# A change to a kernel

A Trainium2 kernel in Tile for eight cores. Each change is traced through the code before it is run; then its result is given, and at the end why.

## The inputs

From the reference program:

~~~python
D_MODEL = 2048
BATCH = 1
SEQ = 256
DEPTH = 1
GRID_W = 64
CTX_LEN = 256
EPS = 1e-6
POOL_GROUPS = 4
POOL_WINDOWS = (2, 4, 8, 16)
POOL_W = D_MODEL // 2
POOL_GC = POOL_W // POOL_GROUPS
POOL_OUT = D_MODEL // POOL_GROUPS
FOUR_GROUPS = 4
FOUR_W = D_MODEL // 2
FOUR_GC = FOUR_W // FOUR_GROUPS
D_SSD = D_MODEL
HEAD_DIM = 64
SSD_HEADS = D_SSD // HEAD_DIM
SSD_GROUPS = 4
HEADS_PER_GROUP = SSD_HEADS // SSD_GROUPS
D_STATE = 128
CONV_W = 5
CHUNK = 128
D_FF = ((8 * D_MODEL // 3 + 255) // 256) * 256
XBC = D_SSD + 2 * SSD_GROUPS * D_STATE
SSD_IN = XBC + 2 * SSD_HEADS
Z_OFF = SSD_IN
POOL_OFF = Z_OFF + D_SSD
FOUR_OFF = POOL_OFF + POOL_W
GATE_OFF = FOUR_OFF + FOUR_W
N_IN = GATE_OFF + 3 * D_MODEL
kernel_name = "hybrid_pool_fourier_ssd_prefix_dit"
_drawn_inputs = setup_float32
def setup_float32(seed: int = 0) -> dict:
    key = jax.random.key(0)
    ks = jax.random.split(key, 26)
    f32 = jnp.float32
    nrm = lambda k, shape, s: jax.random.normal(k, shape, f32) * s
    dt0 = jnp.exp(jax.random.uniform(ks[12], (DEPTH, 2, SSD_HEADS), f32, math.log(1e-3), math.log(1e-1)))
    return {
        "x": nrm(ks[0], (BATCH, SEQ, D_MODEL), 1.0),
        "c": nrm(ks[1], (BATCH, D_MODEL), 1.0),
        "ctx": nrm(ks[2], (BATCH, CTX_LEN, D_MODEL), 1.0),
        "c_ctx": nrm(ks[3], (D_MODEL,), 1.0),
        "w_ada": nrm(ks[4], (DEPTH, D_MODEL, 6 * D_MODEL), 0.5 * D_MODEL ** -0.5),
        "b_ada": nrm(ks[5], (DEPTH, 6 * D_MODEL), 0.01),
        "norm_mix_w": 1.0 + nrm(ks[6], (DEPTH, D_MODEL), 0.05),
        "norm_ffn_w": 1.0 + nrm(ks[7], (DEPTH, D_MODEL), 0.05),
        "w_in": nrm(ks[8], (DEPTH, D_MODEL, N_IN), D_MODEL ** -0.5),
        "conv_w": nrm(ks[9], (DEPTH, CONV_W, XBC), CONV_W ** -0.5),
        "conv_b": nrm(ks[10], (DEPTH, XBC), 0.01),
        "a_log": jnp.log(jax.random.uniform(ks[11], (DEPTH, 2, SSD_HEADS), f32, 1.0, 16.0)),
        "dt_bias": dt0 + jnp.log(-jnp.expm1(-dt0)),
        "d_skip": 1.0 + nrm(ks[13], (DEPTH, SSD_HEADS), 0.1),
        "ssd_norm_w": 1.0 + nrm(ks[14], (DEPTH, D_SSD), 0.05),
        "w_ssd_out": nrm(ks[15], (DEPTH, D_SSD, D_MODEL), D_SSD ** -0.5),
        "w_pool": nrm(ks[16], (DEPTH, POOL_GROUPS, POOL_GC, POOL_OUT), POOL_GC ** -0.5),
        "pool_scale": 1.0 + nrm(ks[17], (DEPTH, D_MODEL), 0.05),
        "w_fourier": nrm(ks[18], (DEPTH, FOUR_W, D_MODEL), FOUR_W ** -0.5),
        "w_out": nrm(ks[19], (DEPTH, D_MODEL, D_MODEL), D_MODEL ** -0.5),
        "w_ffn_gate": nrm(ks[20], (DEPTH, D_MODEL, D_FF), D_MODEL ** -0.5),
        "w_ffn_up": nrm(ks[21], (DEPTH, D_MODEL, D_FF), D_MODEL ** -0.5),
        "w_ffn_down": nrm(ks[22], (DEPTH, D_FF, D_MODEL), D_FF ** -0.5),
        "final_norm_w": 1.0 + nrm(ks[23], (D_MODEL,), 0.05),
    }
def setup_float32(seed=0):
    import zlib
    import numpy as np
    out = dict(_drawn_inputs(seed))
    spreads = {}
    factors = {'ctx': 5.477,
     'c_ctx': 5.234,
     'b_ada': 4.558,
     'norm_mix_w': 3.438,
     'norm_ffn_w': 3.723,
     'conv_b': 59.61,
     'd_skip': 200.0,
     'ssd_norm_w': 23.834,
     'pool_scale': 6.794}
    for name, (base, spread) in spreads.items():
        noise = np.random.default_rng([zlib.crc32(name.encode()), seed]).standard_normal(out[name].shape)
        drawn = base * np.exp(spread * noise) if base else spread * noise
        out[name] = __import__('jax').numpy.asarray(drawn.astype(out[name].dtype))
    for name, factor in factors.items():
        out[name] = (out[name] * factor).astype(out[name].dtype)
    return out
def setup_inputs():
    return {k: jnp.asarray(v).astype(jnp.bfloat16) for k, v in setup_float32(0).items()}
~~~

## The kernel

This version passes the check below. Parts that the changes do not touch are left out, as marked.

~~~python
import numpy as np
import ml_dtypes
from concourse import mybir
import concourse.bass as bass
BF = mybir.dt.bfloat16
F32 = mybir.dt.float32
ACT = mybir.ActivationFunctionType
ALU = mybir.AluOpType
ET = mybir.EngineType
RG = [list(range(8))]
EPS = 1e-6
CORE = ("core_a", "core_b", "hbm")
def input_shard_spec():
    return {
        "w_ssd_out": (None, None, CORE),
        "w_fourier": (None, None, CORE),
        "w_out": (None, None, CORE),
        "w_ffn_gate": (None, None, CORE),
        "w_ffn_up": (None, None, CORE),
        "w_ffn_down": (None, CORE, None),
    }
def _box(n, w):
    i = np.arange(n)
    lo = np.clip(i - w // 2, 0, n)
    hi = np.clip(i + (w - w // 2), 0, n)
    m = np.zeros((n, n))
    for r in range(n):
        m[r, lo[r]:hi[r]] = 1.0 / (hi[r] - lo[r])
    return m
def _constants():
    b16 = ml_dtypes.bfloat16
    t = np.arange(128)
    U = (t[:, None] <= t[None, :]).astype(np.float32)
    L = (t[:, None] >= t[None, :]).astype(np.float32)
    tri = np.concatenate([U, np.ones((128, 128), np.float32), L], axis=1).astype(b16)
    a = 2 * np.pi * np.outer(np.arange(256), np.arange(256)) / 256
    C, S = np.cos(a) / 16, np.sin(a) / 16
# ... lines 38 to 48 left out
    selc = np.zeros((128, 8), np.float32)
# ... lines 50 to 52 left out
    return tri, np.eye(128).astype(b16), kc, cc, selc.astype(b16)
def bc(ap, axis, shape):
    return ap.unsqueeze(axis).to_broadcast(shape)
def kernel(tc, ins, outs):
    nc = tc.nc
    PE, V, A, G = nc.tensor, nc.vector, nc.scalar, nc.gpsimd
# ... lines 59 to 63 left out
    grpG = nc.gpsimd.partition_id() // 2
# ... lines 65 to 68 left out
    def after(later, earlier, why):
        tc.add_manual_dep(later.ins, earlier.ins.name, mybir.DependencyInfo(mybir.DependencyClass.Sync, mybir.DependencyReason.DATA), reason=why)
# ... lines 71 to 84 left out
    with tc.tile_pool(name="big", bufs=1) as big, tc.tile_pool(name="sm", bufs=1) as sm, \
            tc.tile_pool(name="ps", bufs=8, space=bass.MemoryType.PSUM) as pp, \
            tc.manual_schedule(engines={ET.PE, ET.SP, ET.DVE, ET.Activation, ET.Pool}):
        def B(name, shape, off, dt=BF):
            return big.tile(shape, dt, name=name, offset=off)
        def T(name, shape, dt=BF, tag=None):
            return sm.tile(shape, dt, name=name, tag=tag or name)
        def PS(name, shape, dt=F32):
            return pp.tile(shape, dt, name=name, tag="bank")
        def mm(o, l, r, start=False, stop=False):
            return PE.matmul(o, l, r, start=start, stop=stop, skip_group_check=True)
# ... lines 96 to 124 left out
        nc.scalar.dma_start(out=rowsA[:], in_=bada[:, bass.ds(pidA * 256, 256)])
        nc.scalar.dma_start(out=rowsN[:], in_=ins["norm_mix_w"][0][bass.ds(pidA * 256, 256)].rearrange("(j p) -> j p", p=128))
        small = []
        def ld(out, in_):
            small.append((out, in_))
        def rowld(r0, vec, off, n):
            ld(rows[r0:r0 + n, :], vec[bass.ds(off, n * 128)].rearrange("(j p) -> j p", p=128))
        brow = T("brow", [1, 288])
        V.memset(brow[0:1, 16:32], 0.0)
        for ct in range(3):
            off = pid * 256 + ct * 128 if ct < 2 else (pid % 2) * 512 + grp * 128 + 2048
            ld(rows[16 + 5 * ct:21 + 5 * ct, :], ins["conv_w"][0][:, bass.ds(off, 128)])
            if ct != 1:
                rowld(36 + ct, ins["conv_b"][0], off, 2 if ct == 0 else 1)
        for i, n in enumerate(("dt_bias", "a_log")):
            ld(brow[0:1, 8 * i:8 * i + 8], ins[n][0][:, bass.ds(pid * 4, 4)].unsqueeze(0))
        ld(brow[0:1, 16:20], ins["d_skip"][0][bass.ds(pid * 4, 4)].unsqueeze(0))
        ld(brow[0:1, 32:288], ins["final_norm_w"][bass.ds(pid * 256, 256)].unsqueeze(0))
        rows2 = T("rows2", [6, 128])
        ld(rows2[0:2, :], ins["ssd_norm_w"][0][bass.ds(pid * 256, 256)].rearrange("(j p) -> j p", p=128))
        ld(rows2[4:6, :], ins["norm_ffn_w"][0][bass.ds(pid * 256, 256)].rearrange("(j p) -> j p", p=128))
        ld(rows2[2:4, :], ins["pool_scale"][0][bass.ds(pid * 256, 256)].rearrange("(j p) -> j p", p=128))
        selc = T("selc", [128, 8])
        ld(selc[:], selc_c[:])
        tri = T("tri", [128, 384])
        ld(tri[:], tri_c[:])
        kc = T("kc", [128, 2, 512], tag="cs4")
        cc_ = T("cc", [128, 2, 256], tag="cc")
        def load2(o, i, n=2):
            load(o, i)
            for _ in range(n):
                if small:
                    a, b = small.pop(0)
                    nc.sync.dma_start(out=a, in_=b)
        kp = lambda ap: ap.rearrange("(k p) n -> p k n", p=128)
        pk = lambda ap: ap.rearrange("(p k) n -> p k n", p=128)
        win = kp(ins["w_in"][0])
        wada = pk(ins["w_ada"][0])
        for tt in range(2):
            load(own[32 * tt:32 * tt + 32, :], ins["x" if tt == 0 else "ctx"][0][bass.ds(pid * 32, 32), :])
        for ch in (1, 0):
            for h in range(2):
                load2(ada1[:, 8 * h:8 * h + 8, ch * 256:(ch + 1) * 256], wada[:, 8 * h:8 * h + 8, bass.ds(ch * 2048 + pid * 256, 256)], 2 * (ch == 0))
        load2(w1[:, 0:8, 0:256], win[:, 0:8, bass.ds(pid * 256, 256)], 4)
        ones_r = T("ones_r", [1, 128])
        V.memset(ones_r[:], 1.0)
# ... lines 171 to 175 left out
        G.memset(e8[:], float(np.e))
        class Exchange:
            def __init__(self, *dsts):
                self.cm = tc.collective(replica_groups=RG, shared_outs=list(dsts), sems=len(dsts))
                self.cc = self.cm.__enter__()
                self.n = 0
                self.open = []
            def send(self, dst, src, pattern="R p f -> S p R f", how="repeat"):
                sem = self.cc.sems[self.n]
                self.n += 1
                self.open.append((sem, self.cc.remote_dma_broadcast_einops(dst, src, remote_sem=sem, **{how: pattern}), dst))
            def wait(self, n=1):
                for _ in range(n):
                    sem, inc, dst = self.open.pop(0)
                    self.cc.wait_inc(sem, inc, acquire=[dst])
            def close(self):
                self.cm.__exit__(None, None, None)
        def hilo(dst, src):
            V.tensor_copy(dst[:, 0:2], src)
            return V.tensor_tensor(dst[:, 2:4], src, dst[:, 0:2], ALU.subtract)
        adag = T("adag", [128, 8, 8], F32)
        xa = Exchange(xg[0][:], adag[:], xg[1][:], cg[:])
        cs = T("cs", [128, 16, 2])
        ss = T("ss", [64, 2], F32)
# ... lines 200 to 208 left out
        for h in range(2):
            V.tensor_scalar(own[:, h * 1024:(h + 1) * 1024], own[:, h * 1024:(h + 1) * 1024], rst[:], float(np.sqrt(2048.0)), ALU.mult, ALU.mult)
            for k in range(8 * h, 8 * h + 8):
                PE.transpose(tp[:, k, :], own[:, k * 128:(k + 1) * 128], ident[0:64, 0:64])
            A.copy(xs_[h][:].rearrange("p (k t) -> p k t", k=8), tp[:, 8 * h:8 * h + 8, 0:32])
        V.tensor_copy(cs_[:].rearrange("p (k t) -> p k t", k=16), tp[:, :, 32:64])
        xa.send(xg[0][:], xs_[0][:])
        colpA = PS("colpA", [128, 14], BF)
        for j in range(2):
# ... lines 218 to 220 left out
        V.tensor_copy(colsA[:], colpA[:])
        bada_col = lambda ch: colsA[:, 0:12].rearrange("p (j c) -> p c j", c=6)[:, ch, :]
        adav = T("adav", [128, 2, 4], F32)
        sc_t = T("sc_t", [128, 2, 2], F32)
        for ch in (1, 0):
            ap1 = PS("ap1", [128, 2, 2])
            for j in range(2):
                for k in range(16):
                    mm(ap1[:, j, :], ada1[:, k, ch * 256 + j * 128:ch * 256 + (j + 1) * 128], cs[:, k, :], start=(j == 0 and k == 0), stop=(k == 15))
            for j in range(2):
                if ch == 1:
                    V.tensor_scalar(sc_t[:, j, :], ap1[:, j, :], bada_col(1)[:, j:j + 1], 1.0, ALU.add, ALU.add)
                    V.tensor_scalar(adav[:, j, 0::2], sc_t[:, j, :], colsA[:, 12 + j:13 + j], None, ALU.mult)
                else:
                    adone = V.tensor_scalar(adav[:, j, 1::2], ap1[:, j, :], bada_col(0)[:, j:j + 1], None, ALU.add)
        xa.send(adag[:], adav[:].rearrange("p j v -> p (j v)"))
        xa.send(xg[1][:], xs_[1][:])
        adat = lambda k, v: adag[:, k // 2, 4 * (k % 2) + v:4 * (k % 2) + v + 1]
        held[:] = [adone]
        load2(w1[:, 8:16, 0:256], win[:, 8:16, bass.ds(pid * 256, 256)], 4)
        load2(w1[:, :, 256:384], win[:, :, bass.ds((pid % 2) * 512 + grp * 128 + 2048, 128)], 9)
        wdt = B("wdt", [128, 16, 2, 32], 130048)
        load2(wdt[:].rearrange("p k d q -> p k (d q)")[:, :, 0:36], win[:, :, bass.ds(pid * 4 + 3072, 36)], 8)
        for _ in range(len(small)):
            a_, b_ = small.pop(0)
            nc.sync.dma_start(out=a_, in_=b_)
        for h in range(2):
            load(wz[:, 8 * h:8 * h + 8, :], win[:, 8 * h:8 * h + 8, bass.ds(pid * 256 + 3136, 256)])
        load(kc[:], kc_c[bass.ds(pid, 1)].rearrange("o p a b -> p (o a) b"))
        load(cc_[:], cc_c[bass.ds(pid, 1)].rearrange("o p a b -> p (o a) b"))
        for h in range(2):
            load(wpf[:, 8 * h:8 * h + 8, :], win[:, 8 * h:8 * h + 8, bass.ds(grp * 256 - (pid % 2) * 1024 + 6208, 256)])
        hT = B("hT", [128, 16, 512], 140288)
        def modulate(c0, v, src, ks, plan):
            for k in ks:
                o, a, b = hT[:, k, c0:c0 + 256].rearrange("p (r t) -> p r t", r=8), adat(k, v), adat(k, v + 1)
                e = plan[k % len(plan)]
                if e == "A":
                    A.activation(o, src(k), ACT.Identity, scale=a, bias=b)
                else:
                    {"V": V, "G": G}[e].tensor_scalar(o, src(k), a, b, ALU.mult, ALU.add)
        xsrc = lambda k: xg[k // 8][:, :, (k % 8) * 32:(k % 8) * 32 + 32]
        csrc = lambda k: cg[:, :, k * 32:k * 32 + 32]
        xa.wait(2)
        modulate(0, 0, xsrc, range(8), "VAVG")
        xa.send(cg[:], cs_[:])
        xa.wait(1)
        modulate(0, 0, xsrc, range(8, 16), "VAVG")
        xa.wait(1)
        xa.close()
        uT = T("uT", [128, 3, 260])
        uTc = T("uTc", [128, 3, 260])
        for u in (uT, uTc):
            G.memset(u[:, :, 0:2], 0.0)
            G.memset(u[:, :, 258:260], 0.0)
        def proj(uo, c0, cts, copy=A.copy):
            n = len(cts)
            p_ = PS("pj", [128, 2, 256])
            for k in range(16):
                for i, ct in enumerate(cts):
                    mm(p_[:, i, :], w1[:, k, ct * 128:(ct + 1) * 128], hT[:, k, c0:c0 + 256], start=(i == 0 and k == 0), stop=(k == 15))
            copy(uo[:, cts[0]:cts[0] + n, 2:258], p_[:, 0:n, :])
        dtp = PS("dtp", [128, 4, 8])
        def dtproj(tts):
            for tt in tts:
                for k in range(16):
                    mm(dtp[:, tt, :], hT[:, k, tt * 128:(tt + 1) * 128], wdt[:, k, :, 0:4], start=(tt == 0 and k == 0), stop=(k == 15))
        colp = PS("colp", [128, 48], BF)
        PE.transpose(colp[:], rows[:], ident[0:48, 0:48])
        cols = T("cols", [128, 48], F32)
        V.tensor_copy(cols[:], colp[:])
        def conv(e, u, ct, i, acc, tmp=None):
            w = lambda tap: cols[:, 16 + 5 * ct + tap:17 + 5 * ct + tap]
            def step(tap):
                src = u[:, i, tap:tap + 256]
                if tap == 0:
                    e.tensor_scalar(acc[:], src, w(0), 0.0, ALU.mult, ALU.add)
                elif tmp is None:
                    e.scalar_tensor_tensor(acc[:], src, w(tap), acc[:], ALU.mult, ALU.add)
                else:
                    e.tensor_scalar(tmp[:], src, w(tap), 0.0, ALU.mult, ALU.add)
                    e.tensor_tensor(acc[:], acc[:], tmp[:], ALU.add)
            return [lambda tap=tap: step(tap) for tap in range(5)]
        def run(*chains):
            for steps in zip(*chains):
                for f in steps:
                    f()
        def silu_col(dst, acc, ct):
            A.activation(dst, acc[:], ACT.Silu, bias=cols[:, 36 + ct:37 + ct])
        def to_rows(dst, src, n):
            p_ = PS("trp", [128, 2, 128 * n], BF)
            for tt in range(2):
                for i in range(n):
                    PE.transpose(p_[:, tt, i * 128:(i + 1) * 128], src[:, i, tt * 128:(tt + 1) * 128], ident[:])
            A.copy(dst[:], p_[:])
        proj(uT, 0, [0, 1])
        bcp = PS("bcp", [128, 288])
        mm(bcp[:], ones_r[:], brow[:], start=True, stop=True)
        brd = T("brd", [128, 288], F32)
        V.tensor_copy(brd[:, 0:20], bcp[:, 0:20])
        modulate(256, 2, csrc, range(16), "VAVG")
        A.activation(brd[:, 32:288], bcp[:, 32:288], ACT.Copy, scale=float(np.sqrt(2048.0)))
        nega = T("nega", [128, 8], F32)
        G.tensor_tensor(nega[:], e8[:], brd[:, 8:16], ALU.pow)
        accx = [B("accx%d" % i, [128, 256], 119808 + 1024 * i, F32) for i in range(2)]
        xsT = B("xsT", [128, 2, 256], 125952)
        run(conv(V, uT, 0, 0, accx[0]), conv(V, uT, 1, 1, accx[1]))
        for i in range(2):
            silu_col(xsT[:, i, :], accx[i], i)
        xs = T("xs", [128, 2, 256], tag="xs")
        xc = T("xc", [128, 2, 256], tag="xc")
        xcT = B("xcT", [128, 2, 256], 132096)
        proj(uTc, 256, [0, 1])
        for i in range(2):
            silu_col(xsT[:, i, :], accx[i], i)
        dtproj((0, 1, 2, 3))
        dtv = T("dtv", [128, 4, 8], F32)
        tmp8 = T("tmp8", [128, 4, 8], F32)
        V.tensor_tensor(dtv[:], dtp[:], bc(brd[:, 0:8], 1, [128, 4, 8]), ALU.add)
        V.scalar_tensor_tensor(tmp8[:], dtv[:], -1.0, dtv[:], ALU.mult, ALU.min)
        A.activation(tmp8[:], tmp8[:], ACT.Exp)
        A.activation(tmp8[:], tmp8[:], ACT.Ln, bias=1.0)
        sel = B("sel", [128, 8, 128], 123904)
        G.tensor_copy(sel[:], bc(selc[:], 2, [128, 8, 128]))
        da2 = [T("da2_%d" % i, [128, 2, 128]) for i in range(2)]
        for t_ in da2:
            G.memset(t_[:], 0.0)
        accc = [B("accc%d" % i, [128, 256], 115712 + 1024 * i, F32) for i in range(2)]
        tmpc = [B("tmpc%d" % i, [128, 256], 117760 + 1024 * i, F32) for i in range(2)]
        proj(uT, 0, [2], V.tensor_copy)
        accB = T("accB", [128, 256], F32)
        accC = T("accC", [128, 256], F32)
        run(conv(V, uT, 2, 2, accB))
        proj(uTc, 256, [2])
        wgs = []
        ada2 = []
        def load_wg(i):
            wgs.append(B("wg%d" % i, [128, 16, 256], 57344 + 8192 * i))
            for h in range(2):
                load(wgs[i][:, 8 * h:8 * h + 8, :], win[:, 8 * h:8 * h + 8, bass.ds(pid * 256 + 7232 + 2048 * i, 256)])
        def load_ada2(i, hold=()):
            t_ = B("ada2_%d" % i, [128, 16, 256], adaS[i])
            ada2.append(t_)
            for h in range(2):
                if h == 1:
                    held.extend(hold)
                load(t_[:, 8 * h:8 * h + 8, :], wada[:, 8 * h:8 * h + 8, bass.ds((3, 4, 2, 5)[i] * 2048 + pid * 256, 256)])
        load_wg(0)
        load_wg(1)
        load_ada2(0)
        load_ada2(1)
        load_wg(2)
        load(wpool[:], ins["w_pool"][0][bass.ds(grp, 1), :, bass.ds((pid % 2) * 256, 256)].rearrange("o (c p) e -> p (o c) e", p=128))
        load(wfour[:, 4:8, :], kp(ins["w_fourier"][0])[:, 4:8, :])
        for h in range(2):
            load(wssd[:, 8 * h:8 * h + 8, :], kp(ins["w_ssd_out"][0])[:, 8 * h:8 * h + 8, :])
        to_rows(xs, xsT, 2)
        V.scalar_tensor_tensor(dtv[:], dtv[:], 0.0, tmp8[:], ALU.max, ALU.add)
        dall = T("dall", [128, 4, 8], F32)
        V.scalar_tensor_tensor(dall[:], dtv[:], -1.0, bc(nega[:], 1, [128, 4, 8]), ALU.mult, ALU.mult)
        for tt in range(2):
            d4 = [t_[:, tt, :].rearrange("p (d h q) -> p d h q", d=2, h=2)[:, :, :, 0:4] for t_ in da2]
            src = bc(dall[:, tt, :].rearrange("p (d q) -> p d q", d=2), 2, [128, 2, 2, 4])
            V.tensor_copy(d4[0], src)
            V.tensor_tensor(d4[1], src, d4[0], ALU.subtract)
        dac = T("dac", [128, 2, 2, 2, 4])
        dsrc = dall[:, 2:4, :].rearrange("p t (d q) -> p t d q", d=2)
        V.tensor_copy(dac[:, :, :, 0, :], dsrc)
        V.tensor_tensor(dac[:, :, :, 1, :], dsrc, dac[:, :, :, 0, :], ALU.subtract)
        own_B = T("own_B", [128, 256])
        own_Bc = T("own_Bc", [128, 256])
        silu_col(own_B[:], accB, 2)
        cX = [f for p in zip(conv(G, uTc, 0, 0, accc[0], tmpc[0]), conv(G, uTc, 1, 1, accc[1], tmpc[1])) for f in p]
        run(cX[:8])
        Bg = B("Bg", [128, 8, 256], 12288)
        Bcg = B("Bcg", [128, 8, 256], 119808)
        xbc = Exchange(Bg[:], Bcg[:])
        xbc.send(Bg[:], own_B[:])
        run(cX[8:])
        zp = PS("zp", [128, 2, 256])
        def zproj(j):
            for k in range(16):
                mm(zp[:, j, :], wz[:, k, j * 128:(j + 1) * 128], hT[:, k, 0:256], start=(j == 0 and k == 0), stop=(k == 15))
        zproj(0)
        rp = PS("rp", [128, 256])
        for i in range(2):
            mm(rp[0:64, :], da2[i][:, 0, 0:64], tri[:, 0:256], start=(i == 0))
            mm(rp[0:64, 128:256], da2[i][:, 1, 0:64], tri[:, 0:128], stop=(i == 1))
        for i in range(2):
            mm(rp[64:128, :], da2[i][:, 1, 64:128], tri[:, 128:384], start=(i == 0))
            mm(rp[64:128, 0:128], da2[i][:, 0, 64:128], tri[:, 256:384], stop=(i == 1))
        R = T("R", [128, 256])
        A.copy(R[:], rp[:])
        cd = PS("cd", [128, 2, 2, 2, 4])
        onesf = tri[:, 128:256]
        c8 = lambda t_, tt, d: t_[:, tt, d].rearrange("p i q -> p (i q)")
        mm(c8(cd, 0, 0), tri[:, 256:384], c8(dac, 0, 0), start=True)
        mm(c8(cd, 0, 0), onesf, c8(dac, 1, 0), stop=True)
        mm(c8(cd, 1, 0), tri[:, 256:384], c8(dac, 1, 0), stop=True)
        mm(c8(cd, 0, 1), tri[:, 0:128], c8(dac, 0, 1), stop=True)
        mm(c8(cd, 1, 1), onesf, c8(dac, 0, 1))
        mm(c8(cd, 1, 1), tri[:, 0:128], c8(dac, 1, 1), stop=True)
        cB = conv(V, uTc, 2, 2, accC)
        run(cB[:3])
        V.tensor_tensor(R[32:64, :], rp[32:64, :], R[32:64, :], ALU.subtract)
        V.tensor_tensor(R[96:128, :], rp[96:128, :], R[96:128, :], ALU.subtract)
        wdec = T("wdec", [128, 2, 8], F32)
        wd4 = wdec[:].rearrange("p t (d q) -> p t d q", d=2)
        V.tensor_tensor(wd4, cd[:, :, :, 0, :], dsrc, ALU.subtract)
        V.tensor_tensor(wd4, cd[:, :, :, 1, :], wd4, ALU.add)
        run(cB[3:])
        bcT = T("bcT", [128, 1, 256])
        silu_col(bcT[:, 0, :], accC, 2)
        for i in range(2):
            silu_col(xcT[:, i, :], accc[i], i)
        zproj(1)
        to_rows(own_Bc[:].rearrange("p (t c) -> p t c", t=2), bcT, 1)
        xbc.send(Bcg[:], own_Bc[:])
        q4 = lambda t_, st: t_[:, st, :].rearrange("p (h q) -> p h q", q=64)
        xd = [B("xd%d" % d, [128, 2, 256], 134144 + 1024 * d) for d in range(2)]
        xw = [B("xw%d" % d, [128, 2, 256], 136192 + 1024 * d) for d in range(2)]
        xk = B("xk", [128, 2, 256], 138240)
        for st in range(2):
            G.tensor_tensor(q4(xk, st), q4(xs, st), bc(brd[:, 16:20], 2, [128, 4, 64]), ALU.mult)
            for d in range(2):
                G.tensor_tensor(q4(xd[d], st), q4(xs, st), bc(dtv[:, st, 4 * d:4 * d + 4], 2, [128, 4, 64]), ALU.mult)
        to_rows(xc, xcT, 2)
        A.activation(wdec[:], wdec[:], ACT.Exp)
        V.tensor_tensor(wdec[:], wdec[:], dtv[:, 2:4, :], ALU.mult)
        BC = T("BC", [128, 2, 256])
        xbc.wait(1)
        G.tensor_copy(BC[:], Bg[:, bass.ds(grpG * 2, 2), :])
        for dd in range(2):
            for st in range(2):
                G.tensor_tensor(q4(xw[dd], st), q4(xc, st), bc(wdec[:, st, 4 * dd:4 * dd + 4], 2, [128, 4, 64]), ALU.mult)
        Bc = T("Bc", [128, 2, 128])
        xbc.wait(1)
        G.tensor_copy(Bc[:].rearrange("p t c -> p (t c)"), Bcg[:, bass.ds(grpG * 2, 1), :].rearrange("p o f -> p (o f)"))
        xbc.close()
        tz = T("tz", [128, 2, 256])
        A.activation(tz[:], zp[:], ACT.Tanh, scale=0.5)
        sz = T("sz", [128, 2, 256], tag="sz")
        V.scalar_tensor_tensor(sz[:], tz[:], 1.0, zp[:], ALU.add, ALU.mult)
        asp = PS("asp", [128, 2, 8])
        for st in range(2):
            mm(asp[:, st, :], R[:, st * 128:(st + 1) * 128], selc[:], start=(st == 0), stop=True)
        nA = T("nA", [128, 2, 8], F32)
        V.tensor_scalar(nA[:], asp[:], -1.0, None, ALU.mult)
        eA = B("eA", [128, 8, 256], 95232)
        Ef0 = B("Ef0", [128, 4, 256], 125952)
        Ef1 = B("Ef1", [128, 4, 128], 128000)
        Eb0 = T("Eb0", [128, 4, 128])
        Eb1 = B("Eb1", [128, 4, 256], 130048)
        df0 = B("df0", [128, 4, 256], 107520, F32)
        df1 = B("df1", [128, 4, 128], 111616, F32)
        db0 = B("db0", [128, 4, 128], 113664, F32)
        db1 = B("db1", [128, 4, 256], 115712, F32)
        CBf0 = T("CBf0", [128, 256])
        CBf1 = T("CBf1", [128, 128])
        CBb0 = T("CBb0", [128, 128])
        CBb1 = T("CBb1", [128, 256])
        uf = B("uf", [128, 2, 256], 129024)
        pf = None
        def pfproj(tt):
            for k in range(16):
                mm(pf[:, tt, :], hT[:, k, tt * 128:(tt + 1) * 128], wpf[:, k, :], start=(tt == 0 and k == 0), stop=(k == 15))
        for d in range(2):
            for hh in range(2):
                bp = PS("bp", [128, 2, 256])
                for i in range(2):
                    hd = 4 * d + 2 * hh + i
                    mm(bp[:, i, :], sel[:, hd, :], R[:], start=(i == 0), stop=True)
                for i in range(2):
                    h = 2 * hh + i
                    hd = 4 * d + h
                    if d == 0:
                        V.tensor_scalar(df0[:, h, :], bp[:, i, :], nA[:, 0, hd:hd + 1], 0.0, ALU.add, ALU.min)
                        V.tensor_scalar(df1[:, h, :], bp[:, i, 128:256], nA[:, 1, hd:hd + 1], 0.0, ALU.add, ALU.min)
                    else:
                        V.tensor_scalar(db0[:, h, :], bp[:, i, 0:128], nA[:, 0, hd:hd + 1], 0.0, ALU.add, ALU.min)
                        V.tensor_scalar(db1[:, h, :], bp[:, i, :], nA[:, 1, hd:hd + 1], 0.0, ALU.add, ALU.min)
                A.activation(eA[:, 4 * d + 2 * hh:4 * d + 2 * hh + 2, :], bp[:], ACT.Exp)
            if d == 0:
                pf = PS("pf", [128, 2, 256])
                pfproj(0)
            for E_, D_ in (((Ef0, df0), (Ef1, df1)), ((Eb0, db0), (Eb1, db1)))[d]:
                A.activation(E_[:], D_[:], ACT.Exp)
        pfproj(1)
        A.copy(uf[:], pf[:])
        cbp = PS("cbp", [128, 2, 256])
        for st in range(2):
            mm(cbp[:, st, :], BC[:, 0, st * 128:(st + 1) * 128], BC[:, 1, :], start=(st == 0), stop=True)
        V.tensor_tensor(CBf0[:], cbp[:, 0, :], tri[:, 0:256], ALU.mult)
        V.tensor_tensor(CBf1[:], cbp[:, 1, 128:256], tri[:, 0:128], ALU.mult)
        V.tensor_tensor(CBb0[:], cbp[:, 0, 0:128], tri[:, 256:384], ALU.mult)
        V.tensor_tensor(CBb1[:], cbp[:, 1, :], tri[:, 128:384], ALU.mult)
        for E_, CB, n in ((Ef0, CBf0, 256), (Ef1, CBf1, 128), (Eb0, CBb0, 128), (Eb1, CBb1, 256)):
            V.tensor_tensor(E_[:], E_[:], bc(CB[:], 1, [128, 4, n]), ALU.mult)
        V.tensor_tensor(eA[:], eA[:], bc(BC[:, 1, :], 1, [128, 8, 256]), ALU.mult)
        Y0 = B("Y0", [128, 8, 260], 107520)
        Y1 = B("Y1", [128, 8, 256], 107520 + 4160)
        Fg = B("Fg", [128, 8, 2, 256], 115840)
        fl = lambda t_: t_[:].rearrange("p r c t -> p r (c t)")
        xb = Exchange(Y1[:], Y0[:], fl(Fg))
        th = T("th", [128, 3, 2, 256])
        def gates(i, between=None):
            p_ = PS("gt", [128, 2, 256])
            for j in range(2):
                for k in range(16):
                    if between and j == 1 and k == 5:
                        between()
                    mm(p_[:, j, :], wgs[i][:, k, j * 128:(j + 1) * 128], hT[:, k, 0:256], start=(j == 0 and k == 0), stop=(k == 15))
            A.activation(th[:, i], p_[:], ACT.Tanh, scale=0.5)
        av = T("av", [128, 4, 2], F32)
        def ada_part(i):
            p2 = PS("ap2", [128, 2])
            for j in range(2):
                for k in range(16):
                    mm(p2[:, j:j + 1], ada2[i][:, k, j * 128:(j + 1) * 128], cs[:, k, 0:1], start=(j == 0 and k == 0), stop=(k == 15))
            V.tensor_tensor(av[:, i, :], p2[:], bada_col((3, 4, 2, 5)[i]), ALU.add)
        colp2 = PS("colp2", [128, 6], BF)
        PE.transpose(colp2[:], rows2[:], ident[0:6, 0:6])
        cols2 = T("cols2", [128, 6], F32)
        V.tensor_copy(cols2[:], colp2[:])
        gates(0)
        hs = PS("hs", [128, 2, 256])
        for d in range(2):
            for st in range(2):
                mm(hs[:, d, :], Bc[:, st, :], xw[d][:, st, :], start=(d == 0 and st == 0), stop=(st == 1))
        hst = T("hst", [128, 2, 256])
        A.copy(hst[:], hs[:])
        gf = B("gf", [128, 2, 512], 132096)
        for ct in range(2):
            p_ = PS("gp", [128, 512])
            for tt in range(2):
                mm(p_[:], uf[:, tt, ct * 128:(ct + 1) * 128], kc[:, tt, :], start=(tt == 0), stop=(tt == 1))
            A.copy(gf[:, ct, 0:256], p_[:, 0:256])
            A.activation(gf[:, ct, 256:512], p_[:, 256:512], ACT.Copy, scale=-1.0)
        yp = PS("yp", [128, 2, 256])
        first = True
        for pr in range(2):
            for st in range(2):
                mm(yp[:, pr, st * 128:(st + 1) * 128], xk[:, st, pr * 128:(pr + 1) * 128], ident[:], start=first)
                first = False
        for pr in range(2):
            for i in range(2):
                h = 2 * pr + i
                o = yp[64 * i:64 * i + 64, pr, :]
                hc = slice(h * 64, h * 64 + 64)
                mm(o, xd[0][:, 0, hc], Ef0[:, h, :])
                mm(o[:, 128:256], xd[0][:, 1, hc], Ef1[:, h, :])
                mm(o[:, 0:128], xd[1][:, 0, hc], Eb0[:, h, :])
                mm(o, xd[1][:, 1, hc], Eb1[:, h, :])
                mm(o, hst[:, 0, hc], eA[:, h, :])
                mm(o, hst[:, 1, hc], eA[:, 4 + h, :], stop=True)
        yz = T("yz", [128, 2, 256])
        V.tensor_tensor(yz[:], yp[:], sz[:], ALU.mult)
# ... lines 578 to 584 left out
        for o in range(2):
            for ct in range(2):
                for i in range(2):
                    mm(fp[:, o, :], (cc_, kc)[i][:, ct, (256 + o * 128 if i else o * 128):(384 + o * 128 if i else 128 + o * 128)], gf[:, ct, i * 256:(i + 1) * 256], start=(o == 0 and ct == 0 and i == 0), stop=(ct == 1 and i == 1))
        f0 = T("f0", [128, 2, 256])
        A.copy(f0[:], fp[:])
        ada_part(1)
        Af = T("Af", [128, 2], F32)
        V.scalar_tensor_tensor(Af[:], av[:, 1, :], 1.0, cols2[:, 4:6], ALU.add, ALU.mult)
        ssp = PS("ssp", [128, 2])
        for tt in range(2):
            for j in range(2):
                mm(ssp[:, tt:tt + 1], sq[:, j, tt * 128:(tt + 1) * 128], ones_c[:], start=(tt == 0 and j == 0), stop=(j == 1))
        ydone = hilo(y0[:, 256:260], ssp[:])
        xb.send(Y1[:], y1[:])
        xb.send(Y0[:], y0[:])
        xb.send(fl(Fg), f0[:].rearrange("p c t -> p (c t)"))
        load_ada2(2, [ydone])
        for h in range(2):
            load(wout[:, 8 * h:8 * h + 8, :], kp(ins["w_out"][0])[:, 8 * h:8 * h + 8, :])
        xown = T("xown", [128, 2, 256])
        load(xown[:], ins["x"][0].rearrange("(a p) d -> p a d", p=128)[:, :, bass.ds(pid * 256, 256)])
        xb.wait(2)
        gates(1)
        ssg = T("ssg", [128, 4, 2], F32)
# ... lines 610 to 612 left out
        dg8 = T("dg8", [128, 8, 128])
        V.tensor_tensor(dg8[:], bc(ident[:], 1, [128, 8, 128]), bc(ssg[:].rearrange("p g t -> p (g t)"), 2, [128, 8, 128]), ALU.mult)
        rb = T("rb", [128, 4, 256], tag="cs4")
        yn = B("yn", [128, 8, 2, 256], 132096)
        def scale_y():
            for i in range(2):
                p_ = PS("rbp", [128, 2, 256])
                mm(p_[:].rearrange("p a b -> p (a b)"), ones_m[:], dg8[:, 4 * i:4 * i + 4, :].rearrange("p a b -> p (a b)"), start=True, stop=True)
                A.copy(rb[:, 2 * i:2 * i + 2, :], p_[:])
            for t in range(2):
                ts = slice(t * 128, (t + 1) * 128)
                for g in range(4):
                    w = bc(rb[:, g, ts], 1, [128, 2, 128])
                    V.tensor_tensor(yn[:, 2 * g:2 * g + 2, 0, ts], Y0[:, 2 * g:2 * g + 2, ts], w, ALU.mult)
                    V.tensor_tensor(yn[:, 2 * g:2 * g + 2, 1, ts], Y1[:, 2 * g:2 * g + 2, ts], w, ALU.mult)
        gates(2, scale_y)
        xb.wait(1)
        xb.close()
        gus = [B("gu%d" % q, [128, 4, 1408], 11264 * q) for q in range(4)]
        wgt, wup = kp(ins["w_ffn_gate"][0]), kp(ins["w_ffn_up"][0])
        def load_gu2(q, h, a):
            load(gus[q][:, 2 * a:2 * a + 2, 704 * h:704 * h + 704], (wgt, wup)[h][:, 4 * q + 2 * a:4 * q + 2 * a + 2, :])
        def load_gu(q, h):
            load(gus[q][:, :, 704 * h:704 * h + 704], (wgt, wup)[h][:, 4 * q:4 * q + 4, :])
        load_gu(0, 0)
        def gu(k, m):
            w = gus[k // 4][:, k % 4, :]
            if m == 5:
                return gu5[:, k, :]
            return w[:, m * 128:(m + 1) * 128] if m < 5 else w[:, 704 + (m - 6) * 128:704 + (m - 5) * 128]
        C_ = [B("C%d" % t, [128, 8, 256], 140480 + 4096 * t) for t in range(2)]
        D_ = [B("D0", [128, 8, 256], 124032), B("D1", [128, 8, 258], 148672)]
        Ds = T("Ds", [128, 8, 4])
        xcd = Exchange(C_[0][:], C_[1][:], D_[0][:], D_[1][:], Ds[:])
        m32s = T("m32s", [128, 2, 128], F32, tag="cc")
        ypl = T("ypl_s", [128, 2, 128], F32)
# ... lines 649 to 651 left out
        for t in range(2):
            ppl = PS("ypl", [128, 2, 128])
            for j in range(2):
                for ct in range(2):
                    mm(ppl[:, j, :], wpool[:, ct, j * 128:(j + 1) * 128], Fg[:, bass.ds(grpP * 2 + 1, 1), ct, tsl[t]].rearrange("p o t -> p (o t)"), start=(j == 0 and ct == 0), stop=(ct == 1))
            pfo = PS("yfo", [128, 2, 128])
            for j in range(2):
                for r in range(8):
                    mm(pfo[:, j, :], wfour[:, r, j * 128:(j + 1) * 128], Fg[:, 2 * (r // 2), r % 2, tsl[t]], start=(j == 0 and r == 0), stop=(r == 7))
            for j in range(2):
                A.activation(ypl[:, j, :], ppl[:, j, :], ACT.Copy, scale=cols2[:, 2 + j:3 + j])
# ... lines 663 to 666 left out
            for j in range(2):
                for k in range(16):
                    mm(ysp[:, j, :], wssd[:, k, j * 128:(j + 1) * 128], yn[:, k // 2, k % 2, tsl[t]], start=(j == 0 and k == 0), stop=(k == 15))
            V.scalar_tensor_tensor(m32s[:], th[:, 2, :, tsl[t]], 1.0, ysp[:], ALU.add, ALU.mult)
            mbdone = V.tensor_tensor(mb[t][:], m32s[:], ypl[:], ALU.add)
            xcd.send(C_[t][:], mb[t][:].rearrange("p j t -> p (j t)"))
            if t == 0:
                held[:] = [mbdone]
                load_gu2(0, 1, 0)
                load_gu2(0, 1, 1)
            else:
                held[:] = [mbdone]
                load_gu2(1, 0, 0)
        xcd.wait(2)
        ada_part(2)
        gm = T("gm", [128, 2], F32)
        V.tensor_scalar(gm[:], av[:, 2, :], 0.5, None, ALU.mult)
        gmA = T("gmA", [128, 2], F32)
        V.tensor_tensor(gmA[:], gm[:], Af[:], ALU.mult)
# ... lines 686 to 689 left out
        xT = T("xT", [128, 2, 256])
        A.copy(xT[:], xTp[:])
        gu5 = B("gu5", [128, 16, 128], 95232)
        def pack5(q, a=0, n=4):
            V.tensor_copy(gu5[:, 4 * q + a:4 * q + a + n, :].rearrange("p k (a c) -> p k a c", a=2), gus[q][:, a:a + n].rearrange("p k (a c) -> p k a c", a=2)[:, :, :, 640:704])
        xTA = B("xTA", [128, 2, 256], 153600, F32)
        for j in range(2):
            V.tensor_scalar(xTA[:, j, :], xT[:, j, :], Af[:, j:j + 1], None, ALU.mult)
        pack5(0)
        olp = [PS("olp%d" % t, [128, 2, 128]) for t in range(2)]
        xn32 = T("xn32", [128, 2, 256], F32, tag="dg")
        xhi = T("xhi", [128, 2, 256], tag="xc")
        xlo = T("xlo", [128, 2, 256], tag="xs")
        sq2 = T("sq2", [128, 2, 256], tag="sz")
        s_ = [T("s0", [128, 256]), T("s1", [128, 258])]
        ssq = T("ssq", [128, 4])
        scol = lambda t, j: slice(j * (128 + t), j * (128 + t) + 128)
        for t in range(2):
            for j2 in range(2):
# ... lines 709 to 728 left out
        xcd.send(D_[1][:], s_[1][:])
        xcd.wait(1)
        wdn = B("wdn", [128, 6, 2048], 45056)
        G.memset(wdn[64:128, 5, :], 0.0)
# ... lines 733 to 737 left out
        NB = (4, 3)
        slot = [{m: (i // n, i % n) for i, m in enumerate(order)} for n in NB]
        acc = [[PS("acc%d%d" % (t, i), [128, NB[t], 128 + t]) for i in range(3 + t)] for t in range(2)]
        def ffn(t, q, k0=0, n=4):
            w = 128 + t
            for m in order:
                a_, b_ = slot[t][m]
                for k in range(4 * q + k0, 4 * q + k0 + n):
                    mm(acc[t][a_][:, b_, :], gu(k, m), D_[t][:, k // 2, (k % 2) * w:(k % 2) * w + w], start=(b_ == 0 and k == 0), stop=(k == 15))
# ... lines 747 to 755 left out
        G.tensor_tensor(xlo[:], xn32[:], xhi[:], ALU.subtract)
        xcd.wait(2)
        xcd.close()
        ffn(0, 1, 0, 2)
# ... lines 760 to 808 left out
        def down(jj, s2, t, p_, nj):
            for i in range(2):
                for j in range(nj):
                    et = 2 * (2 * s2 + i) + (j if nj == 2 else jj)
                    for q in (5, 0, 1, 2, 3, 4):
                        mm(p_[:, i, j, :], wdn[:, q, et * 128:(et + 1) * 128], hid[:, q, tsx[t]], start=(i == 0 and j == 0 and q == 5), stop=(q == 4))
        def evac(n, part, p_, s2):
            (V.tensor_copy if n % 2 == 0 else A.copy)(part[:, 2 * s2:2 * s2 + 2], p_[:])
# ... lines 817 to 828 left out
        def residual(t, xf, j):
            mm(xf[j][:], xhi[:, j, tsx[t]], ident[:], start=True)
            mm(xf[j][:], xlo[:, j, tsx[t]], ident[:])
        def add_partials(t, xf, j):
            for r in range(8):
                mm(xf[j][:], E0[:, r, j, :] if t == 0 else E1[j][:, r, 0, :], dgf[:, j, :], stop=(r == 7))
        fo = [[T("fo%d%d" % (t, j), [128, 128 + 2 * j]) for j in range(2)] if t else T("fo0", [128, 258]) for t in range(2)]
        ss4 = T("ss4", [128, 2, 2], F32)
        def rows(t, xf, j):
            A.activation(sq2[:, j, tsx[t]], xf[j][:], ACT.Square, accum_out=ss4[:, t, j:j + 1])
            o = fo[1][j] if t else fo[0]
            c = 0 if t else 128 * j
            V.tensor_tensor(o[:, c:c + 128], xf[j][:], brd[:, 32 + 128 * j:160 + 128 * j], ALU.mult)
            if j == 0:
                V.tensor_scalar(ss4[:, t, 0:1], ss4[:, t, 0:1], 256 * EPS, None, ALU.add)
            else:
                c += 128
                V.tensor_tensor(o[:, c:c + 1], ss4[:, t, 0:1], ss4[:, t, 1:2], ALU.add)
                return V.scalar_tensor_tensor(o[:, c + 1:c + 2], ss4[:, t, 0:1], ss4[:, t, 1:2], o[:, c:c + 1], ALU.add, ALU.subtract)
        def rstd(t, S):
            rf = T("rf%d" % t, [128, 1], F32)
            V.tensor_reduce(rf[:], S, axis=mybir.AxisListType.XY, op=ALU.add)
            G.tensor_tensor(rf[:], rf[:], neghalf[:, 0:1], ALU.pow)
            return rf
        def finish(t, F_, rf):
            o_ = B("o%d" % t, [128, 8, 2, 128], 117888 + 4096 * t)
            def store(a, n):
                return nc.sync.dma_start(out=out[0, tsx[t], a * 256:(a + n) * 256], in_=o_[:, a:a + n].rearrange("p a j c -> p (a j c)"))
# ... lines 857 to 868 left out
        for jj in range(2):
# ... lines 870 to 874 left out
            if jj == 0:
# ... lines 876 to 880 left out
                for j in range(2):
                    residual(0, xf0, j)
                xe.wait(1)
                for j in range(2):
                    add_partials(0, xf0, j)
                    rows(0, xf0, j)
                xe.send(F0[:], fo[0][:])
        xe.wait(2)
        rf0 = rstd(0, F0[:, :, 256:258])
        xf1 = [PS("xf", [128, 128]) for _ in range(2)]
# ... lines 891 to 895 left out
        store0 = finish(0, F0, rf0)
        xe.wait(1)
        add_partials(1, xf1, 1)
        fdone = rows(1, xf1, 1)
        xe.send(F1[1][:], fo[1][1][:])
        after(store0(), fdone, "exchange first")
        xe.wait(2)
        finish(1, F1, rstd(1, F1[1][:, :, 128:130]))
        xe.close()
~~~

## The check

Each version is built for the chip and then run in the instruction-level simulator with its race detector on. The run must end, and the outputs must be finite and agree with the reference within bounds. A version can fail by a data race, a semaphore race, a deadlock, NaN or inf, wrong values, a read of memory that it has not written, or a refusal by the build. The simulator fills memory that was never written with NaN and refuses most reads of bytes that still belong to an earlier tile. Tile gives a tile its slot at its first write; tiles of one tag take their slots in the order in which the code first writes them, while other ready work may be reordered; a deadlock over slots is found when the kernel is built.

## Change 1, to the kernel above

~~~diff
--- before.py
+++ after.py
@@ -325,8 +325,6 @@
         accx = [B("accx%d" % i, [128, 256], 119808 + 1024 * i, F32) for i in range(2)]
         xsT = B("xsT", [128, 2, 256], 125952)
         run(conv(V, uT, 0, 0, accx[0]), conv(V, uT, 1, 1, accx[1]))
-        for i in range(2):
-            silu_col(xsT[:, i, :], accx[i], i)
         xs = T("xs", [128, 2, 256], tag="xs")
         xc = T("xc", [128, 2, 256], tag="xc")
         xcT = B("xcT", [128, 2, 256], 132096)
@@ -347,6 +345,9 @@
             G.memset(t_[:], 0.0)
         accc = [B("accc%d" % i, [128, 256], 115712 + 1024 * i, F32) for i in range(2)]
         tmpc = [B("tmpc%d" % i, [128, 256], 117760 + 1024 * i, F32) for i in range(2)]
+        Bg = B("Bg", [128, 8, 256], 12288)
+        Bcg = B("Bcg", [128, 8, 256], 49152)
+        xbc = Exchange(Bg[:], Bcg[:])
         proj(uT, 0, [2], V.tensor_copy)
         accB = T("accB", [128, 256], F32)
         accC = T("accC", [128, 256], F32)
@@ -392,9 +393,6 @@
         silu_col(own_B[:], accB, 2)
         cX = [f for p in zip(conv(G, uTc, 0, 0, accc[0], tmpc[0]), conv(G, uTc, 1, 1, accc[1], tmpc[1])) for f in p]
         run(cX[:8])
-        Bg = B("Bg", [128, 8, 256], 12288)
-        Bcg = B("Bcg", [128, 8, 256], 119808)
-        xbc = Exchange(Bg[:], Bcg[:])
         xbc.send(Bg[:], own_B[:])
         run(cX[8:])
         zp = PS("zp", [128, 2, 256])
@@ -402,7 +400,8 @@
             for k in range(16):
                 mm(zp[:, j, :], wz[:, k, j * 128:(j + 1) * 128], hT[:, k, 0:256], start=(j == 0 and k == 0), stop=(k == 15))
         zproj(0)
-        rp = PS("rp", [128, 256])
+        rc = PS("rc", [128, 304])
+        rp = rc[:, 0:256]
         for i in range(2):
             mm(rp[0:64, :], da2[i][:, 0, 0:64], tri[:, 0:256], start=(i == 0))
             mm(rp[0:64, 128:256], da2[i][:, 1, 0:64], tri[:, 0:128], stop=(i == 1))
@@ -410,11 +409,11 @@
             mm(rp[64:128, :], da2[i][:, 1, 64:128], tri[:, 128:384], start=(i == 0))
             mm(rp[64:128, 0:128], da2[i][:, 0, 64:128], tri[:, 256:384], stop=(i == 1))
         R = T("R", [128, 256])
-        A.copy(R[:], rp[:])
-        cd = PS("cd", [128, 2, 2, 2, 4])
+        A.copy(R[:], rp)
+        cd = rc[:, 256:288].rearrange("p (t d i q) -> p t d i q", t=2, d=2, i=2)
         onesf = tri[:, 128:256]
         c8 = lambda t_, tt, d: t_[:, tt, d].rearrange("p i q -> p (i q)")
-        mm(c8(cd, 0, 0), tri[:, 256:384], c8(dac, 0, 0), start=True)
+        mm(c8(cd, 0, 0), tri[:, 256:384], c8(dac, 0, 0))
         mm(c8(cd, 0, 0), onesf, c8(dac, 1, 0), stop=True)
         mm(c8(cd, 1, 0), tri[:, 256:384], c8(dac, 1, 0), stop=True)
         mm(c8(cd, 0, 1), tri[:, 0:128], c8(dac, 0, 1), stop=True)
@@ -434,38 +433,16 @@
         for i in range(2):
             silu_col(xcT[:, i, :], accc[i], i)
         zproj(1)
-        to_rows(own_Bc[:].rearrange("p (t c) -> p t c", t=2), bcT, 1)
-        xbc.send(Bcg[:], own_Bc[:])
-        q4 = lambda t_, st: t_[:, st, :].rearrange("p (h q) -> p h q", q=64)
-        xd = [B("xd%d" % d, [128, 2, 256], 134144 + 1024 * d) for d in range(2)]
-        xw = [B("xw%d" % d, [128, 2, 256], 136192 + 1024 * d) for d in range(2)]
-        xk = B("xk", [128, 2, 256], 138240)
-        for st in range(2):
-            G.tensor_tensor(q4(xk, st), q4(xs, st), bc(brd[:, 16:20], 2, [128, 4, 64]), ALU.mult)
-            for d in range(2):
-                G.tensor_tensor(q4(xd[d], st), q4(xs, st), bc(dtv[:, st, 4 * d:4 * d + 4], 2, [128, 4, 64]), ALU.mult)
-        to_rows(xc, xcT, 2)
         A.activation(wdec[:], wdec[:], ACT.Exp)
-        V.tensor_tensor(wdec[:], wdec[:], dtv[:, 2:4, :], ALU.mult)
-        BC = T("BC", [128, 2, 256])
-        xbc.wait(1)
-        G.tensor_copy(BC[:], Bg[:, bass.ds(grpG * 2, 2), :])
-        for dd in range(2):
-            for st in range(2):
-                G.tensor_tensor(q4(xw[dd], st), q4(xc, st), bc(wdec[:, st, 4 * dd:4 * dd + 4], 2, [128, 4, 64]), ALU.mult)
-        Bc = T("Bc", [128, 2, 128])
-        xbc.wait(1)
-        G.tensor_copy(Bc[:].rearrange("p t c -> p (t c)"), Bcg[:, bass.ds(grpG * 2, 1), :].rearrange("p o f -> p (o f)"))
-        xbc.close()
         tz = T("tz", [128, 2, 256])
         A.activation(tz[:], zp[:], ACT.Tanh, scale=0.5)
         sz = T("sz", [128, 2, 256], tag="sz")
         V.scalar_tensor_tensor(sz[:], tz[:], 1.0, zp[:], ALU.add, ALU.mult)
-        asp = PS("asp", [128, 2, 8])
+        asp = rc[:, 288:304].rearrange("p (t h) -> p t h", t=2)
         for st in range(2):
-            mm(asp[:, st, :], R[:, st * 128:(st + 1) * 128], selc[:], start=(st == 0), stop=True)
+            mm(asp[:, st, :], R[:, st * 128:(st + 1) * 128], selc[:], stop=True)
         nA = T("nA", [128, 2, 8], F32)
-        V.tensor_scalar(nA[:], asp[:], -1.0, None, ALU.mult)
+        V.tensor_scalar(nA[:], asp, -1.0, None, ALU.mult)
         eA = B("eA", [128, 8, 256], 95232)
         Ef0 = B("Ef0", [128, 4, 256], 125952)
         Ef1 = B("Ef1", [128, 4, 128], 128000)
@@ -486,6 +463,8 @@
                 mm(pf[:, tt, :], hT[:, k, tt * 128:(tt + 1) * 128], wpf[:, k, :], start=(tt == 0 and k == 0), stop=(k == 15))
         for d in range(2):
             for hh in range(2):
+                if d == 1 and hh == 1:
+                    pfproj(1)
                 bp = PS("bp", [128, 2, 256])
                 for i in range(2):
                     hd = 4 * d + 2 * hh + i
@@ -503,9 +482,30 @@
             if d == 0:
                 pf = PS("pf", [128, 2, 256])
                 pfproj(0)
+                to_rows(own_Bc[:].rearrange("p (t c) -> p t c", t=2), bcT, 1)
+                to_rows(xc, xcT, 2)
+                V.tensor_tensor(wdec[:], wdec[:], dtv[:, 2:4, :], ALU.mult)
+                q4 = lambda t_, st: t_[:, st, :].rearrange("p (h q) -> p h q", q=64)
+                xd = [B("xd%d" % dd, [128, 2, 256], 134144 + 1024 * dd) for dd in range(2)]
+                xw = [B("xw%d" % dd, [128, 2, 256], 136192 + 1024 * dd) for dd in range(2)]
+                xk = B("xk", [128, 2, 256], 138240)
+                for st in range(2):
+                    G.tensor_tensor(q4(xk, st), q4(xs, st), bc(brd[:, 16:20], 2, [128, 4, 64]), ALU.mult)
+                    for dd in range(2):
+                        G.tensor_tensor(q4(xd[dd], st), q4(xs, st), bc(dtv[:, st, 4 * dd:4 * dd + 4], 2, [128, 4, 64]), ALU.mult)
+                xbc.send(Bcg[:], own_Bc[:])
+                BC = T("BC", [128, 2, 256])
+                xbc.wait(1)
+                G.tensor_copy(BC[:], Bg[:, bass.ds(grpG * 2, 2), :])
+                for dd in range(2):
+                    for st in range(2):
+                        G.tensor_tensor(q4(xw[dd], st), q4(xc, st), bc(wdec[:, st, 4 * dd:4 * dd + 4], 2, [128, 4, 64]), ALU.mult)
+                Bc = T("Bc", [128, 2, 128])
+                xbc.wait(1)
+                G.tensor_copy(Bc[:].rearrange("p t c -> p (t c)"), Bcg[:, bass.ds(grpG * 2, 1), :].rearrange("p o f -> p (o f)"))
+                xbc.close()
             for E_, D_ in (((Ef0, df0), (Ef1, df1)), ((Eb0, db0), (Eb1, db1)))[d]:
                 A.activation(E_[:], D_[:], ACT.Exp)
-        pfproj(1)
         A.copy(uf[:], pf[:])
         cbp = PS("cbp", [128, 2, 256])
         for st in range(2):
~~~

### Trace

1. The hunks, in order.
- Hunk 1 removes the first `silu_col(xsT[:, i, :], accx[i], i)` pair (ACT; `accx`, `xsT`).
- Hunk 2 creates `Bg` (12288), `Bcg` (now 49152, was 119808) and `xbc` before `proj(uT, 0, [2], ...)`.
- Hunk 3 removes those lines from their old place.
- Hunks 4 and 5 put `rp`, `cd` and later `asp` into one PSUM tile `rc` [128, 304], tag "bank", and drop `start=True` on `cd`.
- Hunk 6 removes the `own_Bc` and `xc` transposes, the Bcg send, `xd`/`xw`/`xk`, `BC`, `Bc`, the two waits and the close; `asp` becomes a slice and loses its start.
- Hunk 7 calls `pfproj(1)` before the last `bp`.
- Hunk 8 reinserts the removed block under `if d == 0` after `pfproj(0)`, with the loop variable `dd`, and drops the old `pfproj(1)`.

2. Does `xsT` still get written before it is read? The remaining pair after `proj(uTc, 256, [0, 1])` is `silu_col(xsT[:, i, :], accx[i], i)` for i = 0, 1. It reads the same `accx`, whose five taps were issued by `run(conv(V, uT, 0, 0, ...), ...)`. Nothing between the two places reads `xsT`; its reader is `to_rows(xs, xsT, 2)`, further down. The removed pair computed the same values, so this closes.

3. Who owns the bytes of `Bg` at its new, earlier creation? `Bg` spans 12288 to 16384. The two `proj(..., [2])` calls still come after it and read `w1[:, k, 256:384]`. `w1` needs 16*384*2 = 12288 bytes, and its offset is among the left-out lines. If it starts at 0 it ends exactly where `Bg` starts; an overlap would have the exchange claim weights still needed. The printed lines show no overlap.

4. Who owns 49152 to 53248? The printed offsets near it are `wg0` at 57344, `gus[3]` ending at 45056, and `wdn` from 45056, both of the latter much later. The offsets of `cg`, `wz`, `wpf`, `wssd`, `wfour` and `adaS` are left out. `cg` is 8*512*2 = 8192 bytes, which would fit 49152 to 57344 exactly, and its last reader, `modulate(256, 2, csrc, range(16), "VAVG")`, stands before the new lines. No printed line puts a load such as `load_ada2(0)` or `wssd` there before the `Bcg` read. This stays an unseen risk.

5. Is the exchange protocol intact? `xa.close()` precedes `xbc` creation. The sends are `Bg` with sems[0], then `Bcg` with sems[1]; `wait` pops in that order. In the new block `xbc.send(Bcg[:], own_Bc[:])` stands before the first `xbc.wait(1)`, so every core has sent both before it waits. `xbc.close()` follows both copies, and `xb` opens afterwards. No count changes.

6. Are the accumulation bits right in `rc`? The layout is rp 0:256, cd 256:288 (2*2*2*4 = 32), asp 288:304 (2*8 = 16): 304*4 = 1216 bytes, inside a 2 KiB bank. The rp matmul with i = 0 on partitions 0:64 has start and the one on 64:128 has start. The Trainium skill's PSUM page says that such a matmul clears the bits of the whole bank on the quadrants it writes. All four quadrants are therefore clear in columns 256:304.
- `c8(cd, 0, 0)` first overwrites columns 256:264, then its second matmul adds.
- `c8(cd, 1, 0)` overwrites once, and so does `c8(cd, 0, 1)`.
- `c8(cd, 1, 1)` overwrites and then adds.
- `asp[:, 0, :]` and `asp[:, 1, :]` each overwrite 8 fresh columns.
No start comes later in this bank, so rp is not disturbed either.

7. Can PE and ACT or DVE meet in that bank? `A.copy(R[:], rp)` reads while the cd matmuls come next, and the DVE subtractions read `rp[32:64, :]`. All are accesses of the one tile `rc`, and Tile tracks bank overlap between engines within a tensor. The cd matmuls therefore wait for the copy, the DVE reads follow the cd matmuls, and the asp matmuls wait for those reads and for R. The order costs time but has no cycle: R depends on rp only, wdec on cd, asp on R.

8. Are the sliced views legal? `rp[0:64, :]` is a slice of a slice, the form already used by `o[:, 128:256]`. `cd[:, tt, d]` leaves i, q contiguous. `cd[:, :, :, 0, :]` gives [128, 2, 2, 4], equal to `dsrc`. Each DVE operation has one PSUM tensor input. `asp` has shape [128, 2, 8], equal to `nA`.

9. Does the block inside `if d == 0` clobber loop names? Its loops use `st` and `dd`; the comprehensions also use `dd`. The next line indexes `[d]` with d = 0 still. At d = 0, `pf` is made, `pfproj(0)` runs, then the block. At d = 1, hh = 0 only bp runs; at hh = 1 `pfproj(1)` adds 16 matmuls with no start into `pf[:, 1, :]`, whose bits were cleared by tt = 0, k = 0. `A.copy(uf[:], pf[:])` follows both.

10. Are the moved values produced before their readers?
- `wdec`: Exp on ACT stays earlier, the DVE multiply by `dtv` is in the block, and the Pool product `xw` follows it.
- `xc`: `to_rows(xc, xcT, 2)` precedes `xw`; `xcT` was written by `silu_col` before `zproj(1)`.
- `own_Bc`: filled by `to_rows` before its send.
- `BC` is first read by `cbp`, after both d trips; `Bc`, `xw`, `xd` and `xk` are first read at `hs` and `yp`.

11. Do the later-created tiles now overlap live ones? `xd` is 134144 to 136192, `xw` to 138240, `xk` to 139264; `hT` starts at 140288. `xcT` ends at 133120, `Eb1` at 132096. `df0` to `db1` span 107520 to 119808, over `accc` and `tmpc` at 115712 to 119808; those were last read by the `xcT` silu, before `db1` is written. `Ef0` covers `xsT`, whose transpose comes earlier. `gf` at 132096 to 134144 comes after the `xcT` read. This closes.

12. Can a queue cycle or bank shortage arise? Around the block the bank tiles are bp, bp, pf, trp, trp, bp, bp, cbp. Each is evacuated by a line before a later one needs its slot; only pf stays long, and `zp` and `rc` end at `sz` and `nA`, above. PE runs the d = 1 `bp` without needing `BC`, ACT's transpose copies need only PE, and Pool waits for remote data that peers send before their own waits. No engine waits on work behind itself.

13. Weighing: nothing certain was found. The riskiest new access is the early claim of 12288 and 49152 from steps 3 and 4, whose neighbours are left out. The riskiest printed one is start-less `cd` and `asp`, closed by the two rp starts over all four quadrants. The forecast is that the version passes.

Verdict before the run: it passes the check (chance of passing: 75 in 100).

### Result

The version passed the check.

## Why change 1 passed

A near version read memory that it had not written, or went out of bounds:

~~~text
concourse.bass_interp.WorkerFailure: Worker process crashed during simulation: 2 (exit code 1), 6 (exit code 1), 7 (exit code 1), 8 (exit code 1)
Worker 2 raised RuntimeError: Attempt to read data for sbuf tensor db0_715 (id: 95) accessed memory that's potentially conflicting with
- xg1_121 (line 89, id: 14)
(The other workers' errors are in this exception's `raised`, and on stderr.)
~~~

From that version to this one:

~~~diff
--- before.py
+++ after.py
@@ -487,11 +487,11 @@
                 V.tensor_tensor(wdec[:], wdec[:], dtv[:, 2:4, :], ALU.mult)
                 q4 = lambda t_, st: t_[:, st, :].rearrange("p (h q) -> p h q", q=64)
-                xd = [B("xd%d" % d, [128, 2, 256], 134144 + 1024 * d) for d in range(2)]
-                xw = [B("xw%d" % d, [128, 2, 256], 136192 + 1024 * d) for d in range(2)]
+                xd = [B("xd%d" % dd, [128, 2, 256], 134144 + 1024 * dd) for dd in range(2)]
+                xw = [B("xw%d" % dd, [128, 2, 256], 136192 + 1024 * dd) for dd in range(2)]
                 xk = B("xk", [128, 2, 256], 138240)
                 for st in range(2):
                     G.tensor_tensor(q4(xk, st), q4(xs, st), bc(brd[:, 16:20], 2, [128, 4, 64]), ALU.mult)
-                    for d in range(2):
-                        G.tensor_tensor(q4(xd[d], st), q4(xs, st), bc(dtv[:, st, 4 * d:4 * d + 4], 2, [128, 4, 64]), ALU.mult)
+                    for dd in range(2):
+                        G.tensor_tensor(q4(xd[dd], st), q4(xs, st), bc(dtv[:, st, 4 * dd:4 * dd + 4], 2, [128, 4, 64]), ALU.mult)
                 xbc.send(Bcg[:], own_Bc[:])
                 BC = T("BC", [128, 2, 256])
~~~

The place that could most easily break is the block moved under `if d == 0:`, which sits inside `for d in range(2):` while the next line still indexes `(((Ef0, df0), (Ef1, df1)), ((Eb0, db0), (Eb1, db1)))[d]`. The statement `for dd in range(2):` leaves the outer `d` at 0, so the first trip exponentiates `df0` and `df1`, both just written.

In the near version that inner loop was `for d in range(2):`. A Python `for` statement rebinds its name in the enclosing function, so `d` was 1 at the index. The first trip then ran `A.activation(E_[:], D_[:], ACT.Exp)` on `db0` before any `V.tensor_scalar(db0...` had written it. The message fits: a read of `db0_715` conflicting with `xg1_121`, an earlier tile whose bytes `db0` (113664 to 115712) had not taken over. `db0` has no other reader. The two comprehensions, also renamed, have their own scope and could not cause this.

The rule is Python's scoping, seen in the code; the refusal of the earlier tile's bytes is the checker's.

The trace in hindsight. Step 9 decided it: it saw that the loops use `dd` and that `[d]` is indexed "with d = 0 still". Two side statements are false. Step 5, "before it waits": `xbc.wait(1)` reaches `wait_inc`, which executes nothing; the `G.tensor_copy` readers of `Bg` and `Bcg` wait, and the ordering conclusion stands. Step 11, "last read by the xcT silu": true of `accc` only; `tmpc` is last read by `e.tensor_tensor(acc[:], acc[:], tmp[:], ALU.add)` in the last tap of `conv`, still before `db1` is written. Steps 3 and 4 rested on left-out offsets; the pass settles, for the simulator, that the claims at 12288 and 49152 raise no conflict. The start-less `cd` and `asp` gave right values there; a chip was not run.

To carry over. When a block is moved into a Python loop body, compare every `for` target in it with the enclosing loop's variable, and check each later use of that variable in the same trip; comprehension targets do not leak.
